# Two-layer gated trunk mixing windowed attention, retention and gated linear attention

A Trainium2 kernel in Tile, and a series of changes to it. Each change is traced through the code, then its result is given.

The kernel runs two layers over eight 128-row tiles of x, normalising and transposing each tile into `hT` and projecting it with weights streamed by `load_unit`. Projections use three float32r passes over high and low halves and accumulate in the `mm` PSUM tiles, while most small products and transposes use the `aux` PSUM tiles. Attention, retention and gated linear attention are written as generators that `pump` issues between matmuls once the modelled time `clk` and their `flags` allow. Intermediate results pass through DRAM tiles such as `tabS`, `aoS` and `mixS`. The order at run time comes from waits generated from the tile accesses and from each tag's fixed number of slots.

## The inputs

The reference program's inputs, by name, type and shape:

~~~text
x: float32 [1, 1024, 1024]
c: float32 [1, 1024]
positions: int32 [1, 1024]
w_mod: float32 [2, 1024, 3072]
b_mod: float32 [2, 3072]
pre_norm_gain: float32 [2, 1024]
post_norm_gain: float32 [2, 1024]
w_in: float32 [2, 1024, 3088]
attn_sinks: float32 [2, 8]
gla_gate_w: float32 [2, 16, 128]
gla_gate_b: float32 [2, 128]
gla_norm_gain: float32 [2, 64]
w_out: float32 [2, 1024, 1024]
~~~

## The kernel

This version passes the check below. Parts that the changes do not touch are left out, as marked.

~~~python
import math
from contextlib import ExitStack
import numpy as np
import concourse.bass as bass
import concourse.tile as tile
from concourse import bass_utils, mybir
from concourse._compat import with_exitstack
F32 = mybir.dt.float32
F32R = mybir.dt.float32r
I32 = mybir.dt.int32
BF16 = mybir.dt.bfloat16
AF = mybir.ActivationFunctionType
ALU = mybir.AluOpType
AX = mybir.AxisListType
P = 128
D = 1024
S = 1024
DEPTH = 2
NT = S // P
NP_ = NT // 2
KT = D // P
EPS = 1e-6
AQ, AK, AV, AG = 0, 512, 640, 768
RQ, RK, RV, RG = 1280, 1536, 1792, 2048
GQ, GK, GV, GG, GA = 2304, 2432, 2560, 2816, 3072
D_IN = 3088
UNITS = [
# ... lines 28 to 34 left out
NU = len(UNITS)
UIDX = {n: i for i, (n, _) in enumerate(UNITS)}
LOG_CLAMP = -24.0
WIDE = ("gg", "rk", "gv", "aq1", "o0")
# ... lines 39 to 64 left out
CONSTS = host_constants()
CNAMES = list(CONSTS)
@with_exitstack
def trunk(ctx: ExitStack, tc: tile.TileContext, ins, cst, out):
    nc = tc.nc
    V, A, G, T = nc.vector, nc.scalar, nc.gpsimd, nc.tensor
# ... lines 71 to 73 left out
    cp = ctx.enter_context(tc.tile_pool(name="const", bufs=1))
    bp = ctx.enter_context(tc.tile_pool(name="big", bufs=NP_ + 2))
    gp = ctx.enter_context(tc.tile_pool(name="work", bufs=2))
    ps = ctx.enter_context(tc.tile_pool(name="psum", bufs=3, space=bass.MemoryType.PSUM))
    dr = ctx.enter_context(tc.tile_pool(name="dram", bufs=1, space=bass.MemoryType.DRAM))
    uid = [0]
    def nm(s):
        uid[0] += 1
        return f"{s}_{uid[0]}"
    def t2(dt=F32):
        return gp.tile([P, 512], dt, tag="t2", name=nm("t2"), bufs=B2)
    def t1(dt=F32):
        return gp.tile([P, 256], dt, tag="t1", name=nm("t1"), bufs=B1)
    def stage():
        return gp.tile([P, 512], F32, tag="st", name=nm("st"), bufs=BST)
    def small(w, dt=F32):
        return gp.tile([P, w], dt, tag="sm", name=nm("sm"), bufs=BS)
    def mm():
        return ps.tile([P, 512], F32, tag="mm", name=nm("mm"), bufs=MMB)
    def aux(dt=F32):
        return ps.tile([P, 512], dt, tag="aux", name=nm("aux"), bufs=8 - MMB)
    def f(ap):
        return ap.bitcast(F32)
    def eng(k):
        return G if EN[k] == "G" else V
    def copy(k, dst, src):
        if EN[k] == "A":
            A.activation(dst, src, AF.Copy)
        else:
            V.tensor_copy(dst, src)
    def dma(k, dst, src):
        {"S": nc.sync, "A": A, "P": G}[EN[k]].dma_start(dst, src)
    def h4(ap):
        return ap.rearrange("p (h q) -> p h q", h=4)
# ... lines 108 to 110 left out
    def mult(dst, lhsT, rhs, start, stop, cost=None):
        T.matmul(dst, lhsT, rhs, start=start, stop=stop)
        if cost is not None:
            clk[0] += cost
            return
        n = 1
        for d in rhs.shape[1:]:
            n *= d
        c = n / 2400.0
        if rhs.dtype == F32R:
            c = max(c, 0.107 if lhsT.shape[-1] > 64 else 0.055)
        else:
            c = max(4 * c, 0.21 if n > 2 else 0.03)
        clk[0] += c
    def transp(dst, src, idn):
        T.transpose(dst, src, idn)
        clk[0] += 0.056 if src.dtype == F32R else 0.109
    def job(gen):
        jobs.append([clk[0], None, gen])
    def flag(name, lat=0.0):
        flags[name] = clk[0] + lat
    def ready(j):
        need = j[1]
        if need is not None and need not in flags:
            return None
        return max(j[0], flags[need]) if need is not None else j[0]
    def step(j):
        try:
            y = next(j[2])
        except StopIteration:
            jobs.remove(j)
            return
        if isinstance(y, tuple):
            j[0], j[1] = clk[0] + y[0], y[1]
        else:
            j[0], j[1] = clk[0] + y, None
    def pump():
        moved = True
        while moved:
            moved = False
            for j in list(jobs):
                r = ready(j)
                if r is not None and r <= clk[0]:
                    step(j)
                    moved = True
                    break
    def await_flag(name):
        while name not in flags or flags[name] > clk[0]:
            pump()
            if name in flags and flags[name] <= clk[0]:
                break
            rs = [r for r in map(ready, jobs) if r is not None]
            if name in flags:
                rs.append(flags[name])
            assert rs, name
            clk[0] = max(clk[0], min(rs))
    def cload(name, dt=F32, eng=nc.sync):
        a = cst[name]
        t = cp.tile(list(a.shape), dt, name="c_" + name)
        eng.dma_start(t, a)
        return t
# ... lines 172 to 175 left out
    pos_i = gp.tile([8, P], I32, tag="row", name="posi", bufs=2)
    A.dma_start(pos_i, pos_in.rearrange("o (t p) -> (o t) p", p=P))
    freq = cload("freq", eng=A)
    c_act = cp.tile([P, 8], F32, name="c_act")
# ... lines 180 to 183 left out
    mhalf = cp.tile([P, 4], F32, name="mhalf")
    V.memset(mhalf, -0.5)
    xs = dr.tile([NT, P, D], F32, name="xs")
    mixS = dr.tile([NT, P, 2, KT, P], F32, name="mixS")
    aoS = dr.tile([NT, P, 4, P], F32, name="aoS")
    sgS = dr.tile([NT, P, 256], F32, name="sgS")
    srS = dr.tile([NT, P, 256], F32, name="srS")
    tabS = dr.tile([NP_, P, 2, 256], F32, name="tabS")
    junk = cp.tile([P, 512], BF16, name="junk")
    modc = {}
    modg = {}
    def mod_rows(l, j, eng=nc.sync):
        rows = gp.tile([16, P], F32, tag="row", name=nm("rows"), bufs=2)
        eng.dma_start(rows[0:8, :], b_mod[l:l + 1, j * D:(j + 1) * D].rearrange("o (k p) -> (o k) p", p=P))
        eng.dma_start(rows[8:16, :], pre_g[l:l + 1, :].rearrange("o (k p) -> (o k) p", p=P))
        return rows
    def mod_rows_t(rows, pool=aux):
        pr = pool()
        transp(pr[:, 0:16], rows, ident[0:16, 0:16])
        rc = small(16)
        V.tensor_copy(rc, pr[:, 0:16])
        return rc
    def mod_cols(l, j, hh, pm, rc):
        res = modc[(l, j)]
        ks = slice(4 * hh, 4 * hh + 4)
        if j == 0:
            V.tensor_tensor(res[:, ks], pm[:, 0:4], rc[:, ks], ALU.add)
        else:
            col = small(4)
            V.tensor_tensor(col, pm[:, 0:4], rc[:, ks], ALU.add)
            V.scalar_tensor_tensor(res[:, ks], col, 1.0, rc[:, 8 + 4 * hh:12 + 4 * hh], ALU.add, ALU.mult)
    def mod_tile(l, j):
        modc[(l, j)] = cp.tile([P, KT], F32, name=nm(f"mod{j}"), tag=f"mod{j}")
    def mod_first(rws, between):
# ... lines 218 to 222 left out
        def finish(hh, row, acc):
            pc = mm()
            for b in range(4):
                mult(pc[:, 4 + b:5 + b], acc[:, b * P:(b + 1) * P], ones[:, 0:1], True, True)
            for b in range(4):
                mult(pc[:, b:b + 1], row[0:1, b * P:(b + 1) * P], ones[0:1, 0:1], True, True)
            ks = slice(4 * hh, 4 * hh + 4)
            col = small(4)
            V.tensor_tensor(col, pc[:, 4:8], rc[1][:, ks], ALU.add)
            V.scalar_tensor_tensor(gain[:, ks], col, 1.0, rc[1][:, 8 + 4 * hh:12 + 4 * hh], ALU.add, ALU.mult)
            V.tensor_tensor(shift[:, ks], pc[:, 0:4], rc[0][:, ks], ALU.add)
            flag(("modh", 0, hh), 0.0)
        late = None
        for hh in range(2):
            wm = [bp.tile([P, KT, 512], F32, name=nm("wm"), tag="big") for _ in range(2)]
            acc = t2()
            row = gp.tile([1, 512], F32, tag="acc", name=nm("row"), bufs=1)
# ... lines 240 to 263 left out
    def mod_third(l, j):
# ... lines 265 to 270 left out
        else:
            res = cp.tile([P, D], F32, name=nm("modg"), tag="modg")
            modg[l] = res
        for hh in range(2):
            c0 = j * D + 512 * hh
            acc = gp.tile([P, 512], F32, tag="acc", name=nm("acc"), bufs=1)
# ... lines 277 to 302 left out
    def mod_all(l, js, after=None):
        if after is not None:
            yield (0.0, after)
        for j in js:
            yield from mod_third(l, j)
    sincos = cp.tile([P, NT, 2, 64], F32, name="sincos")
    TWO_PI = 2.0 * math.pi
    def cw_consts(scale):
        rest = TWO_PI
        cs = []
        for _ in range(4):
            e = math.floor(math.log2(abs(rest))) if rest else 0
            q = 2.0 ** (e - 10)
            v = math.floor(rest / q) * q
            cs.append(v)
            rest -= v
        return [v * scale for v in cs]
    MAGIC = 1.5 * 2.0 ** 23
    posr = gp.tile([8, P], F32, tag="t1", name="posr", bufs=B1)
# ... lines 322 to 326 left out
    def tables():
        PIF = float(np.nextafter(np.float32(math.pi), np.float32(0)))
# ... lines 329 to 344 left out
        yield
        red = t2()
        for i, cv in enumerate(cw_consts(1.0)):
            V.scalar_tensor_tensor(red, n2, -cv, red if i else ang, ALU.mult, ALU.add)
            yield
        V.tensor_scalar(red, red, PIF, -PIF, ALU.min, ALU.max)
        yield
        rv = red.rearrange("p (t k) -> p t k", t=NT)
        sn, cs = sincos[:, :, 0, :], sincos[:, :, 1, :]
        A.activation(cs, rv, AF.Sin, scale=0.5)
        A.activation(sn, rv, AF.Sin)
        V.scalar_tensor_tensor(cs, cs, -2.0, cs, ALU.mult, ALU.mult)
        yield
        V.tensor_scalar(cs, cs, 1.0, None, ALU.add)
    def tables_T():
        for p in range(NP_):
            yield L["tt1"]
            rep_ = t2()
            V.tensor_copy(rep_.rearrange("p (s t h k) -> p s t h k", s=2, t=2, h=4),
                          sincos[:, 2 * p:2 * p + 2, :, 0:32].rearrange("p t s k -> p s t k").unsqueeze(3)
                          .to_broadcast((P, 2, 2, 4, 32)))
            yield L["tt2"]
            pt = aux()
            for i in range(4):
                transp(pt[:, i * P:(i + 1) * P], rep_[:, i * P:(i + 1) * P], ident)
            tb = t2()
            A.activation(tb, pt, AF.Copy)
            nc.sync.dma_start(tabS[p], tb.rearrange("p (s n) -> p s n", s=2))
    wtile = {}
    wnext = [0]
    def load_unit(gi):
        l, ui = divmod(gi, NU)
        name, c0 = UNITS[ui]
        src = w_out[l] if name[0] == "o" else w_in[l]
        wide = name in WIDE
        if wide:
            wt = bp.tile([P, 2, KT, 272], F32R, name=nm("ww"), tag="wide", bufs=1)
        else:
            wt = bp.tile([P, 2, KT, 256], F32R, name=nm("w"), tag="big")
        sv = src.rearrange("(k p) n -> p k n", p=P)
        for kc in range(KT // 2):
            st = stage().rearrange("p (k n) -> p k n", k=2)
            dma("lw", st, sv[:, 2 * kc:2 * kc + 2, c0:c0 + 256])
            hi = wt[:, 0, 2 * kc:2 * kc + 2, 0:256]
            if gi == 0:
                A.activation(hi, st, AF.Copy)
            elif gi == 1:
                V.tensor_copy(hi, st)
            else:
                copy(f"whi{kc}", hi, st)
            (G if gi == 0 else eng(f"wlo{kc}")).tensor_tensor(wt[:, 1, 2 * kc:2 * kc + 2, 0:256], st, f(hi), ALU.subtract)
        wtile[gi] = wt
        if name == "gg":
# ... lines 398 to 402 left out
            V.tensor_tensor(gt[:, 1], sg, f(gt[:, 0]), ALU.subtract)
    def load_next(n=1):
        for _ in range(n):
            if wnext[0] < DEPTH * NU:
                load_unit(wnext[0])
                wnext[0] += 1
    def unit(l, name):
        return wtile[l * NU + UIDX[name]]
    PASSES = ((0, 0), (1, 0), (0, 1))
    def accum(dst, lhs_of, rhs_of, ks=range(KT)):
        q = 0
        for a, b in PASSES:
            for k in ks:
                mult(dst, lhs_of(a, k), rhs_of(b, k), q == 0 and ks[0] == 0, q == 3 * len(ks) - 1 and ks[-1] == KT - 1)
                q += 1
                if q % CHUNK == 0:
                    pump()
    def project(dst, l, t, w, n=256, ks=range(KT)):
        if ks[-1] == KT - 1:
            await_flag(("hT", l, t))
        c = slice((t % 2) * P, (t % 2) * P + P)
        h = hT[(l, t // 2)]
        accum(dst, lambda a, k: h[:, a, k, c], lambda b, k: w[:, b, k, 0:n], ks)
    def rstd_of(ss, w, scale, eps):
        r = small(w)
        V.tensor_scalar(r, ss, scale, eps, ALU.mult, ALU.add)
        G.tensor_tensor(r, r, mhalf[:, :w], ALU.pow)
        return r
    def rstd2(ss):
        sst = small(1)
        V.tensor_tensor(sst, ss[:, 0:1], ss[:, 1:2], ALU.add)
        return rstd_of(sst, 1, 1.0 / D, EPS)
    hT = {}
    mark = [None] * 4
    def squares(xt):
        ss = small(2)
        for j in range(2):
            A.activation(junk, xt[j], AF.Square, accum_out=ss[:, j:j + 1])
        return ss
    def pre(l, t, xt, early=False, soon=False):
        p, tt = divmod(t, 2)
        if tt == 0:
            hT[(l, p)] = bp.tile([P, 2, KT, 256], F32R, name=nm("hT"), tag="big")
# ... lines 446 to 455 left out
        def turn(j):
            pts[j] = aux()
            for k in range(4):
                transp(pts[j][:, k * P:(k + 1) * P], xn[j][:, k * P:(k + 1) * P], ident)
# ... lines 460 to 463 left out
        for j in range(2):
# ... lines 465 to 472 left out
            for k in range(4):
# ... lines 474 to 476 left out
                if (j == 0 or k % 2 if early else k in TURN_ACT[j]):
                    A.activation(hf[:, ks], pt[:, ks], AF.Identity, scale=gain, bias=shift)
                else:
                    mark[3] = V.tensor_scalar(hf[:, ks], pt[:, ks], gain, shift, ALU.mult, ALU.add)
            hv = hf.rearrange("p (k n) -> p k n", k=4)
            hi = h[:, 0, 4 * j:4 * j + 4, tt * P:(tt + 1) * P]
            lo = h[:, 1, 4 * j:4 * j + 4, tt * P:(tt + 1) * P]
            mark[0] = A.activation(hi, hv, AF.Copy)
            if early and j == 0:
                late.append((lo, hv, f(hi)))
            else:
                i = (V if early else eng(f"hlo{j}")).tensor_tensor(lo, hv, f(hi), ALU.subtract)
                if early:
                    mark[1] = i
        flag(("hT", l, t), 3.0)
    def load_x(t, xt, eng_):
        for j in range(2):
            eng_.dma_start(xt[j], x_in[0, t * P:(t + 1) * P, 512 * j:512 * j + 512])
    def pre_first(t):
        xt = [t2(), t2()]
        load_x(t, xt, nc.sync)
        yield L["pf3"] + L["pf2"] * (t - 4)
        yield from pre(0, t, xt)
    def mix_tile(dt=F32R):
        return gp.tile([P, 2, KT, P], dt, tag="mx", name=nm("mx"), bufs=2)
    rws = [mod_rows(0, 0, A), mod_rows(0, 1, A)]
    xe = {}
    for t in range(2):
        xk = gp.tile([P, D], F32, tag=f"kT{t}", name=nm("xk"), bufs=1)
        xe[t] = [xk[:, 512 * j:512 * j + 512] for j in range(2)]
        load_x(t, xe[t], A)
    xm = mix_tile(F32).rearrange("p a k q -> p (a k q)")
    for t in (2, 3):
        xe[t] = [xm[:, 1024 * (t - 2) + 512 * j:1024 * (t - 2) + 512 * j + 512] for j in range(2)]
    def between(hh, k):
        if hh == 0 and k == -1:
            load_next()
        elif hh == 0 and k == 3:
            for t in range(2):
                job(pre(0, t, xe[t], True))
            pump()
        elif hh == 0 and k == 5:
            clk[0] += 0.6
            pump()
        elif hh == 1 and k == -1:
            for t in (2, 3):
                load_x(t, xe[t], nc.sync)
    mod_first(rws, between)
    with tc.issue_after(mark[0].ins), tc.issue_after(mark[3].ins):
        for t in (2, 3):
            job(pre(0, t, xe[t], soon=True))
        pump()
    with tc.issue_after(mark[0].ins), tc.issue_after(mark[1].ins):
        load_next()
    for t in range(4, NT):
        job(pre_first(t))
    pump()
    causal = cload("causal")
    mask2 = cload("mask2", I32)
    curmask = cload("curmask", I32)
    rmask = cload("rmask")
    hmask = cload("hmask")
    qdec = cload("qdec")
    kdec = cload("kdec")
    cdt = cload("cdt")
    kv = {}
    gaT = cp.tile([32, 512], F32, name="gaT")
    V.memset(gaT, 1.0)
    stR = cp.tile([P, 2, P], F32, name="stR")
    stG = cp.tile([P, 4, 64], F32, name="stG")
    stC = cp.tile([P, 64], F32, name="stC")
    gz = {}
    def gla_tiles():
        for b in range(2):
            z_ = mix_tile(F32).rearrange("p a k q -> p (a k q)")
            G.memset(z_, 0.0)
            if b == 0:
                gz["kx"] = z_[:, 0:1024].rearrange("p (s c q) -> p s c q", s=4, c=2)
                gz["kd"] = z_[:, 1024:1792].rearrange("p (s q) -> p s q", s=3)
            else:
                gz["sc"] = [z_[:, 1024 * j:1024 * j + 1024].rearrange("p (c h q) -> p c h q", c=2, h=4)
                            for j in range(2)]
    sink8 = cp.tile([P, 2, 8], F32, name="sink8")
    sinkn = small(16)
    nc.sync.dma_start(sinkn, sinks.rearrange("(o a) b -> o (a b)", o=1).to_broadcast((P, 16)))
    for l in range(DEPTH):
        V.tensor_scalar(sink8[:, l].rearrange("p (m r) -> p m r", r=2),
                        sinkn[:, 8 * l:8 * l + 8].rearrange("p (r m) -> p m r", r=2), 8.0, None, ALU.mult)
    gwt = cp.tile([32, 2, P], F32, name="gwt")
    V.memset(gwt, 0.0)
    for l in range(DEPTH):
        nc.sync.dma_start(gwt[0:16, l, :], gw_in[l])
        nc.sync.dma_start(gwt[16:17, l, :], gb_in[l:l + 1, :])
    gn5 = cp.tile([P, 2, 64], F32, name="gn5")
    nc.sync.dma_start(gn5.rearrange("p a b -> p (a b)"),
                      gn_in.rearrange("(o a) b -> o (a b)", o=1).to_broadcast((P, 128)))
    V.tensor_scalar(gn5, gn5, 0.5, None, ALU.mult)
    def rotary(dst, src, nh, t, kind):
        s4 = src.rearrange("p (h c k) -> p h c k", h=nh, c=2)
        sn = sincos[:, t, 0, kind * 32:kind * 32 + 32]
        cs = sincos[:, t, 1, kind * 32:kind * 32 + 32]
        a = t1()
        b = t1()
        a4 = a[:, 0:nh * 64].rearrange("p (h c k) -> p h c k", h=nh, c=2)
        b4 = b[:, 0:nh * 64].rearrange("p (h c k) -> p h c k", h=nh, c=2)
        V.tensor_tensor(a4, s4, cs.unsqueeze(1).unsqueeze(1).to_broadcast((P, nh, 2, 32)), ALU.mult)
        snb = sn.unsqueeze(1).to_broadcast((P, nh, 32))
        V.tensor_tensor(b4[:, :, 0, :], s4[:, :, 1, :], snb, ALU.mult)
        V.tensor_tensor(b4[:, :, 1, :], s4[:, :, 0, :], snb, ALU.mult)
        d4 = dst.rearrange("p (h c k) -> p h c k", h=nh, c=2)
        eng("rot0").tensor_tensor(d4[:, :, 0, :], a4[:, :, 0, :], b4[:, :, 0, :], ALU.subtract)
        eng("rot1").tensor_tensor(d4[:, :, 1, :], a4[:, :, 1, :], b4[:, :, 1, :], ALU.add)
    def new_kv():
        kv.clear()
        kv["kT"] = [gp.tile([P, NT * P], F32R, tag=f"kT{a}", name=nm("kT"), bufs=1) for a in range(2)]
        kv["v"] = {}
    def split(hi, lo, src):
        A.activation(hi, src, AF.Copy)
        V.tensor_tensor(lo, src, f(hi), ALU.subtract)
    def attn_kv(l, t, pk):
        kr = t1()[:, 0:P]
        rotary(kr, pk[:, 0:128], 2, t, 0)
        v = kv["v"]
        v[t] = gp.tile([P, P], F32, tag="va", name=nm("va"), bufs=VDB)
        A.activation(v[t], pk[:, 128:256], AF.Copy)
        yield L["kv1"]
        pt = aux()
        transp(pt[:, 0:P], kr, ident)
        split(kv["kT"][0][:, t * P:(t + 1) * P], kv["kT"][1][:, t * P:(t + 1) * P], pt[:, 0:P])
        flag(("kT", l, t), L["kv2"])
    def attn_rot(l, p, g, pm):
        x = pm.rearrange("p (c n) -> p c n", c=2)
        tab = t2()
        nc.sync.dma_start(tab.rearrange("p (s n) -> p s n", s=2), tabS[p])
        if p % 2 == 0:
            kv["mq"] = mix_tile().rearrange("p a k q -> p (a k q)")
        hi, lo = (kv["mq"][:, 1024 * (p % 2) + 512 * a:1024 * (p % 2) + 512 * a + 512] for a in range(2))
        u, w = t2(), t2()
        uv = u.rearrange("p (c n) -> p c n", c=2)
        wv = w.rearrange("p (c n) -> p c n", c=2)
        V.tensor_tensor(uv, x, tab[:, 256:512].unsqueeze(1).to_broadcast((P, 2, 256)), ALU.mult)
        for c in range(2):
            V.tensor_tensor(wv[:, c], x[:, 1 - c], tab[:, 0:256], ALU.mult)
        V.tensor_tensor(uv[:, 0], uv[:, 0], wv[:, 0], ALU.subtract)
        V.tensor_tensor(uv[:, 1], uv[:, 1], wv[:, 1], ALU.add)
        q = w
        qv = q.rearrange("p (j n) -> p j n", j=2)
        A.activation(q, u, AF.Copy)
        for j in range(2):
            for r in range(2):
                dst, src = 64 * r + 32 * (1 - j), 64 * r + 32 * j
                dma("qst", qv[dst:dst + 32, j], uv[src:src + 32, 1 - j])
        split(hi, lo, q)
        kv[(p, g)] = hi, lo
        flag(("q", l, p, g), L["aq2"])
    def attn_run(l):
        for g in range(2):
            for t in range(NT):
                yield (L["aq1"], ("q", l, t // 2, g))
                yield (0.0, ("kT", l, t))
                job(attn_q(l, t, g, kv[(t // 2, g)]))
    def attn_q(l, t, g, q):
        sm = gp.tile([P, 4, 129], F32, tag="smx", name=nm("smx"), bufs=SMB)
        V.tensor_copy(sm[:, :, 128], sink8[:, l, 4 * g:4 * g + 4])
        if t == 0:
            G.memset(sm[:, :, 0:128], -1e30)
        else:
            vd = gp.tile([P, P], F32, tag="vd", name=nm("vd"), bufs=3)
            G.tensor_tensor(vd, kv["v"][t], kv["v"][t - 1], ALU.subtract)
        pss = [aux(), aux()]
        n = P if t == 0 else 2 * P
        cols = slice((t + 1) * P - n, (t + 1) * P)
        for j in range(2):
            qc = slice(256 * j + P * (t % 2), 256 * j + P * (t % 2) + P)
            for i, (a, b) in enumerate(PASSES):
                for r in range(2):
                    rr = slice(64 * r, 64 * r + 64)
                    mult(pss[r][:, j * n:(j + 1) * n], q[a][rr, qc], kv["kT"][b][rr, cols],
                         i == 0, i == 2, n / 4600.0)
        for r in range(2):
            pv = pss[r][:, 0:2 * n].rearrange("p (j c n) -> p j c n", j=2, n=P)
            sv = sm[:, r:4:2, 0:128]
            if t > 0:
                copy("sprev", sv, pv[:, :, 0, :])
            V.copy_predicated(sv, curmask.unsqueeze(1).to_broadcast((P, 2, P)), pv[:, :, n // P - 1, :])
        mx = small(4)
        V.tensor_reduce(mx, sm, AX.X, ALU.max)
        V.tensor_scalar(mx, mx, -0.125, None, ALU.mult)
        sums = small(4)
        for h in range(4):
            A.activation(sm[:, h, :], sm[:, h, :], AF.Exp, scale=0.125, bias=mx[:, h:h + 1],
                         accum_out=sums[:, h:h + 1])
        rs = small(4)
        V.reciprocal(rs, sums)
        eng("pn").tensor_tensor(sm[:, :, 0:128], sm[:, :, 0:128], rs.unsqueeze(2).to_broadcast((P, 4, P)), ALU.mult)
        yield L["aq3"]
        pp = aux()
        for h in range(4):
            transp(pp[:, h * P:(h + 1) * P], sm[:, h, 0:128], ident)
        pf = t2()
        copy("pf0", pf, pp)
        parts = [(kv["v"][max(t - 1, 0)], pf)]
        if t > 0:
            pr = t2()
            G.affine_select(h4(pr), h4(pf), [[0, 4], [1, P]], ALU.is_ge, 0.0, base=0, channel_multiplier=-1)
            parts.append((vd, pr))
        yield L["aq4"]
        po = aux()
        for q, (vt, pvv) in enumerate(parts):
            for r in range(2):
                mult(po[64 * r:64 * r + 64, 0:256].rearrange("p (j n) -> p j n", j=2), vt[:, 64 * r:64 * r + 64],
                     h4(pvv)[:, r:4:2, :], q == 0, q == len(parts) - 1, 0.215)
        ao = t1()
        copy("aoc", ao, po[:, 0:256])
        dma("sao", aoS[t, :, 2 * g:2 * g + 2, :], ao.rearrange("p (k q) -> p k q", k=2))
        flag(("ao", l, t, g), L["aq5"])
    def store_mix(t, kt0, src, n):
        mh = t1(F32R)
        ml = t1(F32R)
        mhv = mh[:, 0:n * P].rearrange("p (k q) -> p k q", k=n)
        mlv = ml[:, 0:n * P].rearrange("p (k q) -> p k q", k=n)
        copy("mh", mhv, src)
        V.tensor_tensor(mlv, src, f(mhv), ALU.subtract)
        dma("smh", mixS[t, :, 0, kt0:kt0 + n, :], f(mhv))
        dma("sml", mixS[t, :, 1, kt0:kt0 + n, :], f(mlv))
    def head_norm_gate(l, t, po, gate, scale, eps, kt0):
        sq = t1()
        A.activation(sq, po, AF.Square)
        ss = small(4)
        V.tensor_reduce(ss, h4(sq), AX.X, ALU.add)
        r = rstd_of(ss, 4, scale, eps)
        g1 = t1()
        V.tensor_tensor(h4(g1), h4(po), r.unsqueeze(2).to_broadcast((P, 4, 64)), ALU.mult)
        eng("hng").tensor_tensor(g1, g1, gate, ALU.mult)
        yield L["hn1"]
        pt = aux()
        for j in range(2):
            transp(pt[:, j * P:(j + 1) * P], g1[:, j * P:(j + 1) * P], ident)
        store_mix(t, kt0, pt[:, 0:256].rearrange("p (k q) -> p k q", k=2), 2)
        flag(("mix", l, t, kt0), L["hn2"])
    def silu2(pg):
        th = t1()
        A.activation(th, pg, AF.Tanh, scale=0.5)
        sg = t1()
        V.scalar_tensor_tensor(sg, th, 1.0, pg, ALU.add, ALU.mult)
        return sg
    def gla_logits(l, t, pg, pa):
# ... lines 724 to 727 left out
        ga = small(16)
        A.activation(ga, pa, AF.Copy)
        yield L["gz1"]
        if t >= 4:
            yield (0.0, ("z", l, 0))
        pt = aux()
        transp(pt[0:16, 0:P], ga, ident)
        A.activation(gaT[0:16, (t % 4) * P:(t % 4 + 1) * P], pt[0:16, 0:P], AF.Copy)
        flag(("ga", l, t), L["gz2"])
    las = {}
    def gla_log(l, i):
        for t in range(4 * i, 4 * i + 4):
            yield (0.0, ("ga", l, t))
        z = aux()
        mult(z, gwt[:, l, :], gaT, True, True)
        flag(("z", l, i))
        e, la = t2(), t2()
        A.activation(e, z, AF.Abs)
        V.tensor_scalar(la, z, 0.0, None, ALU.min)
        A.activation(e, e, AF.Exp, scale=-1.0)
        A.activation(e, e, AF.Ln, bias=1.0)
        V.tensor_tensor(la, la, e, ALU.subtract)
        V.tensor_scalar(la, la, 1.0 / 16.0, None, ALU.mult)
        las[(l, i)] = la
        flag(("la", l, i), L["gl1"])
    dec = {}
    def b32(ap):
        return ap.rearrange("p (b i) -> p b i", i=32)
    def cb32(ap):
        return ap.rearrange("p (c b i) -> p c b i", c=2, i=32)
    def gla_decays(l, p):
# ... lines 759 to 762 left out
        lc, bc = t1(), t1()
        dA, dB, dC = t2(), t2(), t2()
        bw = dA[:, 0:256]
        V.tensor_scalar(lc, la, LOG_CLAMP, None, ALU.max)
        V.tensor_tensor_scan(bw, rmask, la, 0.0, ALU.mult, ALU.add)
        V.tensor_tensor_scan(bc, rmask, lc, 0.0, ALU.mult, ALU.add)
        ends = b32(bw)[:, :, 31:32]
        V.tensor_tensor(b32(dA[:, 256:512]), ends.to_broadcast((P, 8, 32)), b32(bw), ALU.subtract)
        mid = gp.tile([P, 32], F32, tag="mid", name=nm("mid"), bufs=1)
# ... lines 772 to 779 left out
        g = gp.tile([P, 2, 25], F32, tag="gs", name=nm("gs"), bufs=2)
# ... lines 781 to 793 left out
    QSC = 32.0 ** -0.5
# ... lines 795 to 862 left out
    def gla_out(l, t, po):
        gate = t1()
        dma("lsg", gate, sgS[t])
        yield from head_norm_gate(l, t, po, gate, 1.0 / 64.0, EPS, 6)
    def ret_rot(t, src, dec_):
        r = t1()
        rotary(r, src, 4, t, 1)
        eng("rdec").tensor_tensor(h4(r), h4(r), dec_.unsqueeze(2).to_broadcast((P, 4, 64)), ALU.mult)
        return r
# ... lines 872 to 916 left out
    def y_half(l, t, nh, mixt, ss, yg):
        pm = mm()
        for u in range(2):
            w = unit(l, f"o{2 * nh + u}")
            accum(pm[:, u * 256:(u + 1) * 256],
                  lambda a, k: mixt[:, a, k, :], lambda b, k: w[:, b, k, 0:256])
        A.activation(junk, pm, AF.Square, accum_out=ss[:, nh:nh + 1])
        V.tensor_tensor(yg, pm, modg[l][:, 512 * nh:512 * nh + 512], ALU.mult)
# ... lines 925 to 938 left out
    def load_mix(l, t):
        for kt0 in (0, 2, 4, 6):
            await_flag(("mix", l, t, kt0))
        mixt = mix_tile()
        for a in range(2):
            dma("lmix", f(mixt[:, a]), mixS[t, :, a])
        return mixt
    def finish(l, t, ss, yg, r=None):
        r = rstd2(ss) if r is None else r
        xt = [t2(), t2()]
        for j in range(2):
            sl = slice(512 * j, 512 * j + 512)
            dma("lx", xt[j], x_in[0, t * P:(t + 1) * P, sl] if l == 0 else xs[t, :, sl])
            V.scalar_tensor_tensor(xt[j], yg[j], r, xt[j], ALU.mult, ALU.add)
            dma("sx", out[0, t * P:(t + 1) * P, sl] if l == DEPTH - 1 else xs[t, :, sl], xt[j])
        yield L["fin1"]
        if l + 1 < DEPTH:
            yield from pre(l + 1, t, xt)
    def table_job():
        yield L["tb1"]
        for _ in tables():
            yield L["tb2"]
        flag("tables", 2.0)
        yield from tables_T()
    def layer(l):
        if l == 0:
            job(table_job())
        for p in range(NP_):
            last = p == NP_ - 1
            for name in ("gg", "rg"):
                w = unit(l, name)
                for t in (2 * p, 2 * p + 1):
                    pg = mm()
                    if name == "gg":
                        project(pg[:, 0:272], l, t, w, 272)
                        job(gla_logits(l, t, pg[:, 0:256], pg[:, 256:272]))
                    else:
                        project(pg[:, 0:256], l, t, w)
                        dma("ssr", srS[t], silu2(pg[:, 0:256]))
                    pump()
                if last:
                    load_next()
            if p % 2:
                job(gla_log(l, p // 2))
            if l == 0 and p == 0:
                load_next()
        job(mod_all(l, (2,)))
        if l + 1 < DEPTH:
            job(mod_all(l + 1, (1, 0), ("mod", l, 2)))
        for p in range(NP_):
            job(gla_decays(l, p))
        G.memset(stR, 0.0)
        await_flag("tables")
# ... lines 992 to 1012 left out
        for p in range(NP_):
            last = p == NP_ - 1
            w = unit(l, "gqk")
            h = hT[(l, p)]
            qk = t2()
            pm = mm()
            for kk in range(2):
                accum(pm[:, kk * 256:(kk + 1) * 256], lambda a, k: w[:, a, k, kk * P:(kk + 1) * P],
                      lambda b, k: h[:, b, k, :])
            A.activation(qk[:, 0:256], pm[:, 0:256], AF.Copy, scale=QSC)
            copy("gk", qk[:, 256:512], pm[:, 256:512])
            pump()
            if last:
                load_next()
            w = unit(l, "gv")
            vs = []
            for t in (2 * p, 2 * p + 1):
                pm = mm()
                project(pm[:, 0:256], l, t, w)
                v = t1()
                copy("gv", v, pm[:, 0:256])
                vs.append(v)
                if t % 2:
                    job(gla_core(l, p, qk, vs))
                pump()
            if last:
                load_next()
        new_kv()
        w = unit(l, "kv")
        for t in range(NT):
            pk = mm()
            project(pk[:, 0:256], l, t, w)
            job(attn_kv(l, t, pk))
            pump()
        load_next()
        job(attn_run(l))
        for g in range(2):
            w = unit(l, f"aq{g}")
            for p in range(NP_):
                h = hT[(l, p)]
                pk = mm()
                for c in range(2):
                    accum(pk[:, 256 * c:256 * c + 256], lambda a, k: w[:, a, k, c * P:(c + 1) * P],
                          lambda b, k: h[:, b, k, :])
                attn_rot(l, p, g, pk)
                pump()
            load_next()
        kcq = "p (k c q) -> p k c q"
        pieces = [(p, g) for g in range(2) for p in range(NP_)]
        got = {}
        mx = {}
        def fetch(i):
            p, g = pieces[i]
            for t in (2 * p, 2 * p + 1):
                await_flag(("ao", l, t, g))
            got[i] = t2()
            aov = got[i].rearrange(kcq, k=2, c=2)
            for c in range(2):
                dma("lao", aov[:, :, c, :], aoS[2 * p + c, :, 2 * g:2 * g + 2, :])
        for i, (p, g) in enumerate(pieces):
            h = hT[(l, p)]
            w = unit(l, f"ag{g}")
            pm = mm()
            for kk in range(2):
                accum(pm[:, kk * 256:(kk + 1) * 256], lambda a, k: w[:, a, k, kk * P:(kk + 1) * P],
                      lambda b, k: h[:, b, k, :])
            for n in range(len(got), min(i + 1 + AHEAD, len(pieces))):
                fetch(n)
            if i == len(pieces) - MIXAT:
                mx[0] = load_mix(l, 0)
            ao = got[i]
            th = t2()
            A.activation(th, pm, AF.Tanh, scale=0.5)
            V.scalar_tensor_tensor(th, th, 1.0, pm, ALU.add, ALU.mult)
            V.scalar_tensor_tensor(ao, th, 0.5, ao, ALU.mult, ALU.mult)
# ... lines 1088 to 1100 left out
        for t in range(NT - 2):
# ... lines 1102 to 1104 left out
            for nh in range(2):
                y_half(l, t, nh, mx[t], ss, yg[nh])
            job(finish(l, t, ss, yg))
            pump()
        hold = {}
        for t in range(NT - 2, NT):
            if t + 1 < NT:
                mx[t + 1] = load_mix(l, t + 1)
            hold[t] = (mx[t], small(2), [t2(), t2()])
            y_half(l, t, 0, hold[t][0], hold[t][1], hold[t][2][0])
        load_next(2)
        for t in range(NT - 2, NT):
            r = None
            if t == NT - 1:
                r = y_last(l, hold[t][0], hold[t][1], hold[t][2][1])
            else:
                y_half(l, t, 1, hold[t][0], hold[t][1], hold[t][2][1])
            job(finish(l, t, hold[t][1], hold[t][2], r))
            pump()
        load_next(1)
    for l in range(DEPTH):
        layer(l)
    while jobs:
        clk[0] = max(clk[0], min(r for r in map(ready, jobs) if r is not None))
        pump()
B2, B1, BS, BST, MMB, SMB = 10, 8, 11, 5, 3, 2
EN = {"qst": "S", "smh": "S", "sml": "S", "sm0": "S", "sm1": "S", "lao": "S", "sao": "S", "lmix": "S", "ssg": "S", "lsg": "S", "ssr": "S", "lsr": "A", "lx": "S", "sx": "A", "lw": "S", "lwm": "S", "whi0": "V", "whi1": "A", "whi2": "A", "whi3": "A", "wlo0": "V", "wlo1": "G", "wlo2": "V", "wlo3": "G", "xn0": "V", "xn1": "V", "hlo0": "G", "hlo1": "V", "rot0": "V", "rot1": "V", "rdec": "V", "kslo": "V", "qslo": "V", "vlo": "G", "kT": "A", "qT": "A", "sprev": "A", "pn": "G", "pf0": "A", "aoc": "A", "hng": "V", "mh": "A", "gso": "V", "mg": "V", "mgl": "V", "rT": "A", "rv": "A", "gv": "A", "gk": "A", "ak0": "V", "ak1": "V", "ak2": "V", "ak3": "V", "kd0": "G", "kd1": "G", "kd2": "G", "kx1": "G", "kx2": "G", "kx3": "V", "kx4": "V", "qb": "G", "stx": "V"}
TURN_ACT = ((2,), (0, 3))
L = {"tt1": 8.0, "tt2": 2.6, "tb1": 24.5, "tb2": 0.75, "pf3": 12.0, "pf1": 7.0, "pf2": 4.16, "mod1": 10.6, "mod2": 4.0, "mod3": 14.0, "mod4": 20.69, "mod5": 3.36, "mod6": 0.85, "pre1": 7.44, "kv1": 3.1, "kv2": 1.92, "aq1": 6.0, "aq2": 8.1, "aq3": 14.0, "aq4": 7.73, "aq5": 4.0, "hn1": 8.12, "hn2": 1.97, "gz1": 7.0, "gz2": 8.97, "gl1": 4.35, "gd3": 15.9, "gc1": 0.56, "gc2": 5.75, "gc3": 1.5, "gc4": 2.5, "gc6": 0.86, "gc5": 0.65, "rc1": 0.8, "rc2": 1.09, "rc3": 2.16, "rc4": 1.27, "fin1": 8.09, "lay1": 1.83}
CHUNK = 7
VDB = 8
FIN = 1
AHEAD = 1
MIXAT = 2
_INS = ["x", "c", "positions", "w_mod", "b_mod", "pre_norm_gain", "post_norm_gain", "w_in", "attn_sinks",
        "gla_gate_w", "gla_gate_b", "gla_norm_gain", "w_out"]
def kernel(**inputs):
# ... lines 1142 to 1151 left out
    for name in _INS:
        a = np.ascontiguousarray(inputs[name])
        arrays[f"in_{name}_dram"] = a
        ins[name] = nc.dram_tensor(f"in_{name}_dram", a.shape, mybir.dt.from_np(a.dtype), kind="ExternalInput").ap()
    for name in CNAMES:
        a = np.ascontiguousarray(CONSTS[name])
        arrays[f"cst_{name}_dram"] = a
        cst[name] = nc.dram_tensor(f"cst_{name}_dram", a.shape, mybir.dt.from_np(a.dtype), kind="ExternalInput").ap()
    out = nc.dram_tensor("out_0_dram", (1, S, D), F32, kind="ExternalOutput").ap()
# ... lines 1161 to 1166 left out
~~~

## The check

Each version is built for the chip and then run in the instruction-level simulator with its race detector on. The run must end, and the outputs must be finite and agree with the reference within bounds. A version can fail by a data race (a PSUM bank conflict among them), a semaphore race, a deadlock, NaN or inf, wrong values, a read of memory that it has not written, or a refusal by the build. The simulator fills memory that was never written with NaN and refuses most reads of bytes that still belong to an earlier tile. Tile gives a tile its slot at its first write; tiles of one tag take their slots in the order in which the code first writes them, while other ready work may be reordered; a deadlock over slots is found when the kernel is built.

## Change 1, to the kernel above

~~~diff
--- before.py
+++ after.py
@@ -368,7 +368,7 @@
             for i in range(4):
                 transp(pt[:, i * P:(i + 1) * P], rep_[:, i * P:(i + 1) * P], ident)
             tb = t2()
-            A.activation(tb, pt, AF.Copy)
+            A.activation(tb, pt, AF.Copy, scale=0.125)
             nc.sync.dma_start(tabS[p], tb.rearrange("p (s n) -> p s n", s=2))
     wtile = {}
     wnext = [0]
@@ -540,8 +540,10 @@
     kdec = cload("kdec")
     cdt = cload("cdt")
     kv = {}
-    gaT = cp.tile([32, 512], F32, name="gaT")
-    V.memset(gaT, 1.0)
+    gat = []
+    def new_ga():
+        gat.append(gp.tile([P, NT * P], F32, tag="kT1", name=nm("gaT"), bufs=1)[0:32, 0:512])
+        G.memset(gat[-1], 1.0)
     stR = cp.tile([P, 2, P], F32, name="stR")
     stG = cp.tile([P, 4, 64], F32, name="stG")
     stC = cp.tile([P, 64], F32, name="stC")
@@ -560,8 +562,8 @@
     sinkn = small(16)
     nc.sync.dma_start(sinkn, sinks.rearrange("(o a) b -> o (a b)", o=1).to_broadcast((P, 16)))
     for l in range(DEPTH):
-        V.tensor_scalar(sink8[:, l].rearrange("p (m r) -> p m r", r=2),
-                        sinkn[:, 8 * l:8 * l + 8].rearrange("p (r m) -> p m r", r=2), 8.0, None, ALU.mult)
+        V.tensor_copy(sink8[:, l].rearrange("p (m r) -> p m r", r=2),
+                      sinkn[:, 8 * l:8 * l + 8].rearrange("p (r m) -> p m r", r=2))
     gwt = cp.tile([32, 2, P], F32, name="gwt")
     V.memset(gwt, 0.0)
     for l in range(DEPTH):
@@ -593,6 +595,10 @@
     def split(hi, lo, src):
         A.activation(hi, src, AF.Copy)
         V.tensor_tensor(lo, src, f(hi), ALU.subtract)
+    def split_later(hi, lo, src, name):
+        yield L["aq6"]
+        split(hi, lo, src)
+        flag(name, L["aq2"])
     def attn_kv(l, t, pk):
         kr = t1()[:, 0:P]
         rotary(kr, pk[:, 0:128], 2, t, 0)
@@ -626,9 +632,8 @@
             for r in range(2):
                 dst, src = 64 * r + 32 * (1 - j), 64 * r + 32 * j
                 dma("qst", qv[dst:dst + 32, j], uv[src:src + 32, 1 - j])
-        split(hi, lo, q)
         kv[(p, g)] = hi, lo
-        flag(("q", l, p, g), L["aq2"])
+        job(split_later(hi, lo, q, ("q", l, p, g)))
     def attn_run(l):
         for g in range(2):
             for t in range(NT):
@@ -660,11 +665,10 @@
                 copy("sprev", sv, pv[:, :, 0, :])
             V.copy_predicated(sv, curmask.unsqueeze(1).to_broadcast((P, 2, P)), pv[:, :, n // P - 1, :])
         mx = small(4)
-        V.tensor_reduce(mx, sm, AX.X, ALU.max)
-        V.tensor_scalar(mx, mx, -0.125, None, ALU.mult)
+        V.tensor_reduce(mx, sm, AX.X, ALU.max, negate=True)
         sums = small(4)
         for h in range(4):
-            A.activation(sm[:, h, :], sm[:, h, :], AF.Exp, scale=0.125, bias=mx[:, h:h + 1],
+            A.activation(sm[:, h, :], sm[:, h, :], AF.Exp, bias=mx[:, h:h + 1],
                          accum_out=sums[:, h:h + 1])
         rs = small(4)
         V.reciprocal(rs, sums)
@@ -732,14 +736,14 @@
             yield (0.0, ("z", l, 0))
         pt = aux()
         transp(pt[0:16, 0:P], ga, ident)
-        A.activation(gaT[0:16, (t % 4) * P:(t % 4 + 1) * P], pt[0:16, 0:P], AF.Copy)
+        A.activation(gat[l][0:16, (t % 4) * P:(t % 4 + 1) * P], pt[0:16, 0:P], AF.Copy)
         flag(("ga", l, t), L["gz2"])
     las = {}
     def gla_log(l, i):
         for t in range(4 * i, 4 * i + 4):
             yield (0.0, ("ga", l, t))
         z = aux()
-        mult(z, gwt[:, l, :], gaT, True, True)
+        mult(z, gwt[:, l, :], gat[l], True, True)
         flag(("z", l, i))
         e, la = t2(), t2()
         A.activation(e, z, AF.Abs)
@@ -963,6 +967,7 @@
     def layer(l):
         if l == 0:
             job(table_job())
+        new_ga()
         for p in range(NP_):
             last = p == NP_ - 1
             for name in ("gg", "rg"):
@@ -1127,10 +1132,10 @@
     while jobs:
         clk[0] = max(clk[0], min(r for r in map(ready, jobs) if r is not None))
         pump()
-B2, B1, BS, BST, MMB, SMB = 10, 8, 11, 5, 3, 2
+B2, B1, BS, BST, MMB, SMB = 10, 8, 11, 5, 3, 3
 EN = {"qst": "S", "smh": "S", "sml": "S", "sm0": "S", "sm1": "S", "lao": "S", "sao": "S", "lmix": "S", "ssg": "S", "lsg": "S", "ssr": "S", "lsr": "A", "lx": "S", "sx": "A", "lw": "S", "lwm": "S", "whi0": "V", "whi1": "A", "whi2": "A", "whi3": "A", "wlo0": "V", "wlo1": "G", "wlo2": "V", "wlo3": "G", "xn0": "V", "xn1": "V", "hlo0": "G", "hlo1": "V", "rot0": "V", "rot1": "V", "rdec": "V", "kslo": "V", "qslo": "V", "vlo": "G", "kT": "A", "qT": "A", "sprev": "A", "pn": "G", "pf0": "A", "aoc": "A", "hng": "V", "mh": "A", "gso": "V", "mg": "V", "mgl": "V", "rT": "A", "rv": "A", "gv": "A", "gk": "A", "ak0": "V", "ak1": "V", "ak2": "V", "ak3": "V", "kd0": "G", "kd1": "G", "kd2": "G", "kx1": "G", "kx2": "G", "kx3": "V", "kx4": "V", "qb": "G", "stx": "V"}
 TURN_ACT = ((2,), (0, 3))
-L = {"tt1": 8.0, "tt2": 2.6, "tb1": 24.5, "tb2": 0.75, "pf3": 12.0, "pf1": 7.0, "pf2": 4.16, "mod1": 10.6, "mod2": 4.0, "mod3": 14.0, "mod4": 20.69, "mod5": 3.36, "mod6": 0.85, "pre1": 7.44, "kv1": 3.1, "kv2": 1.92, "aq1": 6.0, "aq2": 8.1, "aq3": 14.0, "aq4": 7.73, "aq5": 4.0, "hn1": 8.12, "hn2": 1.97, "gz1": 7.0, "gz2": 8.97, "gl1": 4.35, "gd3": 15.9, "gc1": 0.56, "gc2": 5.75, "gc3": 1.5, "gc4": 2.5, "gc6": 0.86, "gc5": 0.65, "rc1": 0.8, "rc2": 1.09, "rc3": 2.16, "rc4": 1.27, "fin1": 8.09, "lay1": 1.83}
+L = {"tt1": 8.0, "tt2": 2.6, "tb1": 24.5, "tb2": 0.75, "pf3": 12.0, "pf1": 7.0, "pf2": 4.16, "mod1": 10.6, "mod2": 4.0, "mod3": 14.0, "mod4": 20.69, "mod5": 3.36, "mod6": 0.85, "pre1": 7.44, "kv1": 3.1, "kv2": 1.92, "aq1": 6.0, "aq2": 3.0, "aq6": 6.0, "aq3": 14.0, "aq4": 7.73, "aq5": 4.0, "hn1": 8.12, "hn2": 1.97, "gz1": 7.0, "gz2": 8.97, "gl1": 4.35, "gd3": 15.9, "gc1": 0.56, "gc2": 5.75, "gc3": 1.5, "gc4": 2.5, "gc6": 0.86, "gc5": 0.65, "rc1": 0.8, "rc2": 1.09, "rc3": 2.16, "rc4": 1.27, "fin1": 8.09, "lay1": 1.83}
 CHUNK = 7
 VDB = 8
 FIN = 1
~~~

The change folds the 0.125 score scale into `tabS`, drops the factors in `sink8`, `mx` and `Exp`, gives `gaT` a per-layer tile under tag `kT1`, defers `split` to a job, and sets `SMB` to 3. Two things are to be checked: whether all `gat[l]` accesses are issued before `kv["kT"][1]` is first written, and whether scores, `sink8` and `mx` share one scale in `Exp`.

`gat[l]` is touched by the memset in `new_ga`, eight copies in `gla_logits` and one `mult` in each of two `gla_log` jobs. On `clk`, tile 7 goes from its `ga` copy through `gz1` 7.0 and `gz2` 8.97, so `gla_log(l, 1)` follows it by 16. The `("z", l, 0)` flag it awaits follows tile 3 by 16, and tile 7's `gg` projection ends 21 after tile 3's. Between tile 7's `gg` and `new_kv` stand two `rg` projections (48 × 0.107) and the `gqk`/`gv` loop (4 × 96 × 0.107), at least 46 in all, with a `pump` every 7 multiplies. Every access is issued before `split` first writes `kv["kT"][1]`. Before layer 1's memset, `fetch` has awaited all sixteen `("ao", l, t, g)` flags, so layer 0's `kT` reads precede it.

`tb` carries sine and cosine, both times 0.125, and only the queries use it; `rotary` takes keys from unscaled `sincos`. Scores are q·k/8. `sink8` holds plain sinks, `mx` is the negated maximum over all 129 columns, and `Exp` applies no scale. All three share one scale. `attn_run` still waits for the `q` flag, which `split_later` sets after `split`, so no `attn_q` uses `hi` or `lo` before they are written. The `attn_rot` calls are 48 × 0.107 apart and `split` follows by 6.0, so one held `w`, a new `tab`, `u` and `w`, and four `pf` and `pr` tiles are eight of ten `t2` slots.

Verdict: it passes the check.

Result: the version passed the check.

## Change 2, on top of change 1

~~~diff
--- before.py
+++ after.py
@@ -562,8 +562,8 @@
     sinkn = small(16)
     nc.sync.dma_start(sinkn, sinks.rearrange("(o a) b -> o (a b)", o=1).to_broadcast((P, 16)))
     for l in range(DEPTH):
-        V.tensor_copy(sink8[:, l].rearrange("p (m r) -> p m r", r=2),
-                      sinkn[:, 8 * l:8 * l + 8].rearrange("p (r m) -> p m r", r=2))
+        V.tensor_scalar(sink8[:, l].rearrange("p (m r) -> p m r", r=2),
+                        sinkn[:, 8 * l:8 * l + 8].rearrange("p (r m) -> p m r", r=2), 8.0, None, ALU.mult)
     gwt = cp.tile([32, 2, P], F32, name="gwt")
     V.memset(gwt, 0.0)
     for l in range(DEPTH):
~~~

The change fills `sink8` with the sinks multiplied by 8.0 again, in place of a plain copy. Two things are to be checked: whether column 128 of `sm` is on the same scale as the scores built from `tabS` when the unscaled `Exp` reads both, and whether the negated maximum in `mx` and the totals in `sums` match the reference softmax with that sink.

In the version this starts from, `A.activation(tb, pt, AF.Copy, scale=0.125)` scales both halves of `tabS`. `attn_rot` multiplies the queries by that table, while `rotary` builds the keys from unscaled `sincos`, so the scores copied into `sm[:, :, 0:128]` are q·k/8. Column 128 comes from `V.tensor_copy(sm[:, :, 128], sink8[:, l, 4 * g:4 * g + 4])`, which now holds 8 times the sink. `A.activation(sm[:, h, :], sm[:, h, :], AF.Exp, bias=mx[:, h:h + 1],` has no scale that would bring both to one unit. The sink enters the exponent eight times too large.

`mx` is the negated maximum over all 129 columns. Subtracting it is common to every column and cancels, so it alone does no harm. `sums` does not cancel: it adds exp(8s) where the softmax needs exp(s). With 128 scores of 0 and a sink of 1, the total is 128 + 2981 instead of 128 + 2.7, so each weight is about 24 times too small; a negative sink makes weights too large. `rs` carries this finite error through `pn`, `po` and `aoS` into the output of both layers.

Verdict: it gives wrong values.

Result: the version gave wrong values.

~~~text
output 0 (1, 1024, 1024): relative error 3.656e-01 (under 2e-2 is asked for); farthest at (0, 979, 327): -5.6595659255981445 for 8.097857475280762
~~~

## Change 3, on top of change 1

~~~diff
--- before.py
+++ after.py
@@ -632,8 +632,9 @@
             for r in range(2):
                 dst, src = 64 * r + 32 * (1 - j), 64 * r + 32 * j
                 dma("qst", qv[dst:dst + 32, j], uv[src:src + 32, 1 - j])
+        split(hi, lo, q)
         kv[(p, g)] = hi, lo
-        job(split_later(hi, lo, q, ("q", l, p, g)))
+        flag(("q", l, p, g), L["aq2"])
     def attn_run(l):
         for g in range(2):
             for t in range(NT):
~~~

The change calls `split` inside `attn_rot` again and sets the `q` flag there with `L["aq2"]`, now 3.0, so that `split_later` is unused. Two things are to be checked: whether `split` reads `q` only after the four `qst` transfers into it have landed, and whether the earlier flag issues `attn_q` in an order that leaves no circular wait over `aux`, `smx` and `t2` slots.

`A.activation(q, u, AF.Copy)` writes `q`, which is `w`, and four `qst` transfers overwrite 32-row blocks of the same tile. Both instructions of `split` read all of `q`. Waits are generated from these accesses, and the Trainium skill's page "DMA: Bandwidth & Descriptors" states that the full increment of 16 means the data has landed. `split` therefore reads finished blocks.

`attn_run` yields 6.0 before each tile, so `attn_q` jobs are created at least 6.0 apart. `sm` is last read by the `pp` transposes, 14.0 after the score step and about 15 after its call, and the fourth `sm` comes at 18, so three slots hold. `pss`, `pp` and `po` are each drained in the step that writes them, so no `aux` tile of `attn_q` outlives a step. `pf` and `pr` live for 7.73, which makes four `t2` tiles over two calls.

The first two `mq` of a layer are written where the kernel above writes them, since its `split` stands in the same place. The third and fourth wait in `mx` for earlier score matmuls, which need written queries, `kT` and `aux`, and the earlier flag issues those matmuls sooner than the 8.1 of that kernel. A waiting pair holds one `w` while the next `attn_rot` takes `tab`, `u` and `w`: 4 + 4 is eight of ten `t2` slots. No circle closes.

Verdict: it passes the check.

Result: the version passed the check.
